# A change to a kernel

A Trainium2 kernel in raw Bass. Each change is traced through the code before it is run; then its result is given, and at the end why.

## The inputs

From the reference program:

~~~python
D_MODEL = 1024
BATCH = 1
SEQ = 1024
DEPTH = 1
CHUNK = 64
D_MIX = D_MODEL
M_HEADS = 4
M_WIDTH = D_MIX // 2
M_HEAD_DIM = M_WIDTH // M_HEADS
CONV_K = 4
A_HEAD_DIM = 64
A_WIDTH = D_MIX - M_WIDTH
A_HEADS = A_WIDTH // A_HEAD_DIM
A_KV_HEADS = 2
A_GROUPS = A_HEADS // A_KV_HEADS
WINDOW = 128
W_CHUNKS = WINDOW // CHUNK
REL_BUCKETS = 32
REL_MAX_DIST = 128
N_GROUPS = 4
EXPERTS_PER_GROUP = 4
N_EXPERTS = N_GROUPS * EXPERTS_PER_GROUP
TOP_K_INNER = 2
D_EXPERT = 512
RMS_EPS = 1e-6
PROJ_SIZES = (M_WIDTH, M_WIDTH, M_WIDTH, M_WIDTH, M_HEADS, M_HEADS,
              A_WIDTH, A_KV_HEADS * A_HEAD_DIM, A_KV_HEADS * A_HEAD_DIM)
PROJ_WIDTH = sum(PROJ_SIZES)
F_GATE_OFFSET = 4 * M_WIDTH + M_HEADS
kernel_name = "hymba_mlstm_swa_sink_hier_moe"
_drawn_inputs = setup_inputs
def setup_inputs(seed: int = 0) -> dict:
    key = jax.random.key(seed)
    ks = jax.random.split(key, 20)
    f32 = jnp.float32
    nrm = lambda k, shape, sc: jax.random.normal(k, shape, f32) * sc
    b_in = nrm(ks[2], (DEPTH, PROJ_WIDTH), 0.02)
    b_in = b_in.at[:, F_GATE_OFFSET:F_GATE_OFFSET + M_HEADS].add(jnp.linspace(3.0, 6.0, M_HEADS))
    return {
        "x": nrm(ks[0], (BATCH, SEQ, D_MODEL), 1.0),
        "norm_mix": 1.0 + nrm(ks[1], (DEPTH, D_MODEL), 0.02),
        "w_in": nrm(ks[3], (DEPTH, D_MODEL, PROJ_WIDTH), D_MODEL ** -0.5),
        "b_in": b_in,
        "conv_qk": nrm(ks[4], (DEPTH, CONV_K, 2 * M_WIDTH), CONV_K ** -0.5),
        "mlstm_norm": 1.0 + nrm(ks[5], (DEPTH, M_WIDTH), 0.02),
        "sinks": nrm(ks[6], (DEPTH, A_HEADS), 0.5),
        "rel_bias": nrm(ks[7], (REL_BUCKETS, A_HEADS), 0.5),
        "w_out": nrm(ks[8], (DEPTH, D_MIX, D_MODEL), D_MIX ** -0.5),
        "norm_ffn": 1.0 + nrm(ks[9], (DEPTH, D_MODEL), 0.02),
        "w_grp": nrm(ks[10], (DEPTH, D_MODEL, N_GROUPS), D_MODEL ** -0.5),
        "b_grp": nrm(ks[11], (DEPTH, N_GROUPS), 0.01),
        "w_er": nrm(ks[12], (DEPTH, D_MODEL, N_EXPERTS), D_MODEL ** -0.5),
        "b_er": nrm(ks[13], (DEPTH, N_EXPERTS), 0.01),
        "w_gate": nrm(ks[14], (DEPTH, N_EXPERTS, D_MODEL, D_EXPERT), D_MODEL ** -0.5),
        "w_up": nrm(ks[15], (DEPTH, N_EXPERTS, D_MODEL, D_EXPERT), D_MODEL ** -0.5),
        "w_down": nrm(ks[16], (DEPTH, N_EXPERTS, D_EXPERT, D_MODEL), D_EXPERT ** -0.5),
        "norm_final": 1.0 + nrm(ks[17], (D_MODEL,), 0.02),
    }
def setup_inputs(seed=0):
    import zlib
    import numpy as np
    out = dict(_drawn_inputs(seed))
    spreads = {}
    factors = {'mlstm_norm': 3.302,
     'sinks': 8.0,
     'b_grp': 15.47,
     'b_er': 20.486,
     'norm_final': 8.258,
     'norm_ffn': 3.346}
    for name, (base, spread) in spreads.items():
        noise = np.random.default_rng([zlib.crc32(name.encode()), seed]).standard_normal(out[name].shape)
        drawn = base * np.exp(spread * noise) if base else spread * noise
        out[name] = __import__('jax').numpy.asarray(drawn.astype(out[name].dtype))
    for name, factor in factors.items():
        out[name] = (out[name] * factor).astype(out[name].dtype)
    return out
~~~

## The kernel

This version passes the check below. Parts that the changes do not touch are left out, as marked.

~~~python
from contextlib import ExitStack
import numpy as np
import concourse.bass as bass
from concourse import mybir
P = 128
S = 1024
D = 1024
NT = S // P
KD = D // P
H = 4
QC = 64
NQ = S // QC
A_PAIRS = 4
NE = 16
# ... lines 15 to 17 left out
MAXU = 23
NU = 28
COLS = 128
# ... lines 21 to 28 left out
CONST = {}
# ... lines 30 to 33 left out
    CONST[_n] = (_at, _at + _w)
# ... lines 35 to 49 left out
    put("iota", np.tile(r, (P, 1)))
# ... lines 51 to 64 left out
def build(nc, x, norm_mix, w_in, b_in, conv_qk, mlstm_norm, sinks, rel_bias, w_out, norm_ffn,
          w_grp, b_grp, w_er, b_er, w_gate, w_up, w_down, norm_final, consts, out):
    fp32, f32r, i32 = mybir.dt.float32, mybir.dt.float32r, mybir.dt.int32
    ALU, ACT, AX = mybir.AluOpType, mybir.ActivationFunctionType, mybir.AxisListType
# ... lines 69 to 77 left out
    with ctx:
# ... lines 79 to 87 left out
        def at(name, offset, shape, dt=fp32):
            return nc.alloc_sbuf_tensor_at(name, shape, dt, offset=SLAB0 + offset)
# ... lines 90 to 95 left out
        ones = small("ones", [P, P])
# ... lines 97 to 111 left out
        fin = small("fin", [P, 4 * NT])
        tab = small("tab", [P, 3 * NU + 1], i32)
        idxcs = [small(f"idxc{i}", [P, 2], i32) for i in range(2)]
        idsc = small("idsc", [P, 2], i32)
# ... lines 116 to 122 stand in the diff
        GATE = H * VW
        vm_at = region(4 * NT * (GATE + 512))
        VM = at("VM", vm_at, [P, NT, GATE + 512])
        V1 = VM[:, :, 0:GATE].rearrange("p t (h w) -> p t h w", w=VW)
# ... lines 127 to 139 left out
        rowI, rowF, rowB, rowM, rowA, rowX, rowR = (
            at(n, qk_at + 4 * KB * i, [H, S])
            for i, n in enumerate(("rowI", "rowF", "rowB", "rowM", "rowA", "rowX", "rowR")))
# ... lines 143 to 154 left out
        arg, ptm, qs, kw, t1, sq, ibc = (
            at(n, akv_at + 2 * KB * i, [P, H, P])
            for i, n in enumerate(("arg", "ptm", "qs", "kw", "t1", "sq", "ibc")))
# ... lines 158 to 211 left out
        def tbuf(name, shape, dt=fp32):
            n = 4
            for s in shape[1:]:
                n *= s
            o = t_at[0]
            t_at[0] += -(-n // 32) * 32
            return at(name, o, shape, dt)
        v8 = tbuf("v8", [P, NT, 8])
        gmax = tbuf("gmax", [P, NT])
        ohs = tbuf("ohs", [P, 2, NT, NE])
        oh1, oh2 = ohs[:, 0, :, :], ohs[:, 1, :, :]
        mk = tbuf("mk", [P, NT, NE])
        cum = tbuf("cum", [P, NT + 1, NE])
        posr = tbuf("posr", [P, NT, 2])
        hii = tbuf("hii", [P, NT, 2], i32)
        lowf = tbuf("lowf", [P, NT, 2])
        colf = tbuf("colf", [P, NT, 2])
        tie = tbuf("tie", [P, 4])
        pen = tbuf("pen", [P, 4])
        tie16 = tbuf("tie16", [P, NE])
        elm = tbuf("elm", [P, NE])
        best = tbuf("best", [P, 3])
        prod = tbuf("prod", [P, 2, EARLY, NE])
        assert t_at[0] <= hn_at + 32 * KB
        t_at[0] = hn_at + 24 * KB
        comb = tbuf("comb", [P, NT, NE])
        part = tbuf("part", [P, NT, NE])
        dgl = tbuf("dgl", [P, NT, 4])
        gm = tbuf("gm", [P, 6, NT])
        who = tbuf("who", [P, COLS // 2, 2])
        padf = tbuf("padf", [P, COLS // 2, 2])
        ecol = tbuf("ecol", [P, COLS], i32)
# ... lines 244 to 253 stand in the diff
        fjunk = at("fjunk", qk_at + 48 * KB, [P, D])
        last_tile = at("last_tile", qk_at + 52 * KB, [P, D])
        rows_ = XGS[0]
        def tile_of(i):
            return VM[:, i, 0:D] if i < NT - 1 else last_tile[:, :]
# ... lines 259 to 265 left out
        PS = ctx.enter_context(nc.psum_tensor("PS", [P, 8, 512], fp32))
        def C(name, rows=P):
            lo, hi = CONST[name]
            return cst[0:rows, lo:hi]
        ident = C("ident")
# ... lines 271 to 278 left out
        s_mln = semaphore("s_mln")
# ... lines 280 to 285 left out
        s_nfin = semaphore("s_nfin")
# ... lines 287 to 291 left out
        s_sca = semaphore("s_sca")
# ... lines 293 to 329 left out
        s_tanh = semaphore("s_tanh")
# ... lines 331 to 370 left out
        s_tab = semaphore("s_tab")
        s_idx = semaphore("s_idx")
        s_ids = semaphore("s_ids")
        s_cnt = semaphore("s_cnt")
        s_uni = semaphore("s_uni")
# ... lines 376 to 381 left out
        s_idxc = semaphore("s_idxc")
        s_gath = (semaphore("s_gath"), s_mln)
        s_xt = semaphore("s_xt")
        s_xh = semaphore("s_xh")
        s_xl = semaphore("s_xl")
# ... lines 387 to 398 left out
        s_f4 = semaphore("s_f4")
# ... lines 400 to 458 left out
        def group_lo(dve, g):
            for h in range(2):
                dve.wait_ge(s_phi, 2 * g + h + 1)
                nc.vector.tensor_tensor(WP[:, g % 2, 4 * h:4 * h + 4, 1, :], wraw[:, h, :, :],
                                        WP[:, g % 2, 4 * h:4 * h + 4, 0, :].bitcast(fp32),
                                        ALU.subtract).then_inc(s_plo, 1)
# ... lines 465 to 490 left out
        def _(sp):
# ... lines 492 to 496 left out
            for g in range(NG):
# ... lines 498 to 510 left out
                if g == 1:
                    sp.wait_ge(s_rb, 1)
                    sp.dma_start(bias_rows, rbrow[:, :].unsqueeze(1).to_broadcast([8, QC, 192])).then_inc(s_bias, 16)
# ... lines 514 to 563 left out
            def load_piece(j, e):
                w, k0 = pieces[j]
                nk, width = (4, F) if j < 4 else (2, D)
                src = w[0, bass.ds(e, 1), :, :].rearrange("e (k p) n -> p (e k) n", p=P)[:, k0:k0 + nk, :]
# ... lines 568 to 578 left out
            store_acc(sp, NT - 2)
            store_acc(sp, NT - 1)
            sp.wait_ge(s_tab, 1)
            n_loop = sp.value_load(tab[0:1, 3 * NU:3 * NU + 1], min_val=NE - 2, max_val=MAXU - 1)
# ... lines 583 to 599 stand in the diff
            sp.wait_ge(s_wused, 6 * n_loop + 4 + SPLITS)
            sp.wait_ge(s_xt, 4 * n_loop + 8)
            sp.wait_ge(s_sca, 32 * n_loop + 64)
            for i in range(NT):
                sp.dma_start(tile_of(i), acc_dram[i * P:(i + 1) * P, :]).then_inc(s_vm[i], 16)
            for i in range(NT):
                sp.wait_ge(s_f4, i + 1)
# ... lines 607 to 612 stand in the diff
            pool.wait_ge(s_pw, 1)
            for i in range(NT):
                pool.wait_ge(s_ssq, i + 1)
                nc.gpsimd.tensor_scalar(stat[:, 8 + i:9 + i], stat[:, i:i + 1], 1.0 / D, EPS,
# ... lines 617 to 620 left out
            with nc.allow_non_contiguous_dma(reason="8 sinks"):
                for j in range(2):
                    for h2 in range(2):
                        src = bass.AP(sinks.tensor, sinks.offset + 2 * j + h2, [[0, QC], [4, 2]])
# ... lines 625 to 645 left out
            for h in range(2):
                pool.dma_start(acc_dram[S + P * h:S + P * h + P, :].rearrange("p (a n) -> p a n", n=P),
                               ones[:, :].unsqueeze(1).to_broadcast([P, D // P, P])).then_inc(s_sca, 16)
            pool.wait_ge(s_idx, 1)
            def settle(col):
                nc.gpsimd.tensor_tensor(stat[:, col:col + 1], stat[:, 32:33], stat[:, 32:33], ALU.add)
            def gather_half(hf, rows, par):
                nc.gpsimd.indirect_dma_start(
                    XGS[par][:, hf, :], None, xn_dram, bass.IndirectOffsetOnAxis(ap=rows[:, hf:hf + 1], axis=0)
                ).then_inc(s_gath[par], 16)
            def scatter_half(hf):
# ... lines 657 to 666 stand in the diff
            def gather_gates(rows):
                for hf in range(2):
                    nc.gpsimd.indirect_dma_start(
                        gt[:, hf:hf + 1], None, comb_dram, bass.IndirectOffsetOnAxis(ap=rows[:, hf:hf + 1], axis=0)
                    ).then_inc(s_gate, 16)
            gather_half(0, idx, 0)
            gather_half(1, idx, 0)
# ... lines 674 to 683 stand in the diff
            n_loop = pool.value_load(tab[0:1, 3 * NU:3 * NU + 1], min_val=NE - 2, max_val=MAXU - 1)
            def unit(u, par, more=1):
                here, following = column(u), column(u + 1)
# ... lines 687 to 693 stand in the diff
                        pool.dma_start(XGS[par][0:1, 1, :], xn_dram[0:1, :]).then_inc(s_gath[par], 16)
                pool.wait_ge(s_hb, 2 * u + 2)
                nc.gpsimd.tensor_copy(gixc[:, :], gix[:, bass.ds(following, 2)]).then_inc(s_idxc, 1)
                pool.wait_ge(s_idxc, 3 * u + 2 + more)
                settle(46)
                gather_gates(gixc)
                pool.wait_ge(s_sca, 32 * u + 32)
# ... lines 701 to 707 stand in the diff
                    scatter_half(1)
                with pool.If(filled < 1):
                    pool.dma_start(acc_dram[S + P:S + P + 1, :], YB[0:1, 1, :]).then_inc(s_sca, 16)
                if more:
                    pool.wait_ge(s_gath[par], 16 * u + 64)
                    settle(42)
                pool.wait_ge(s_ye, 2 * u + 4)
                settle(45)
                scatter_half(0)
            with pool.Fori(0, MAXU - 1, 2) as u:
                with pool.If(u < n_loop):
                    unit(u, 0)
                    unit(u + 1, 1)
            unit(n_loop, 0, more=0)
            at_last = column(n_loop + 1)
            pool.wait_ge(s_sca, 32 * n_loop + 64)
            settle(47)
            nc.gpsimd.tensor_copy(idsc[:, :], ids[:, bass.ds(at_last, 2)]).then_inc(s_idxc, 1)
            nc.gpsimd.tensor_copy(idxcs[0][:, :], idx[:, bass.ds(at_last, 2)]).then_inc(s_idxc, 1)
            pool.wait_ge(s_xt, 4 * n_loop + 4)
            settle(48)
            pool.wait_ge(s_idxc, 3 * n_loop + 5)
            settle(49)
            for hf in range(2):
                nc.gpsimd.indirect_dma_start(
                    rows_[:, hf, :], None, acc_dram, bass.IndirectOffsetOnAxis(ap=idxcs[0][:, hf:hf + 1], axis=0)
                ).then_inc(s_gath[0], 16)
# ... lines 735 to 737 left out
            pool.wait_ge(s_out0, 16 * NT // 2)
            pool.wait_ge(s_out1, 16 * NT // 2)
            for n, hf in enumerate((1, 0)):
                pool.wait_ge(s_f4, NT + n + 1)
# ... lines 742 to 749 stand in the diff
            act.dma_start(nmb[:, :], bcast(norm_mix, D)).then_inc(s_nmb, 16)
            for i in range(NT):
                act.wait_ge(s_xin[i], 16)
                if i >= 1:
# ... lines 754 to 767 left out
            A(rowX[:, :], rowX[:, :], ACT.Exp, scale=-1.0).then_inc(s_lf2, 1)
# ... lines 769 to 789 left out
            A(colE[:, :, :], colE[:, :, :], ACT.Exp, scale=-1.0).then_inc(s_cole, 1)
# ... lines 791 to 794 left out
            for j in range(33):
# ... lines 796 to 809 left out
                if j % 2 == 0:
# ... lines 811 to 818 left out
                    if 1 <= c <= 8:
                        act.wait_ge(s_conv, c)
                        dst_ = (kT if c <= 4 else qT)[:, (c - 1) % 4, :]
                        A(tb[:, :], dst_, ACT.Tanh, scale=0.5).then_inc(s_tanh, 1)
# ... lines 823 to 834 left out
                if j >= 25:
# ... lines 836 to 840 left out
                    A(tb[:, 0:512].rearrange("p (a b) -> p a b", a=2), vo[:, i, :, :], ACT.Tanh,
                      scale=0.5).then_inc(s_tanh, 1)
# ... lines 843 to 861 left out
            def hi_piece(u, d):
                later, j = TURN[d] if d else (0, 0)
                act.wait_ge(s_raw[j], 16 * (u + later) + 16)
                act.wait_ge(s_wused, 6 * u + d + 1)
                A(WH[:, d % SPLITS, :], RAW[:, j, :], ACT.Copy).then_inc(s_whi, 1)
# ... lines 867 to 897 left out
            def unit(u, par):
# ... lines 899 to 901 left out
                for hf in (1, 0):
                    A(SG[:, hf, :], PS[:, 2 * hf, :], ACT.Tanh, scale=0.5).then_inc(s_th, 1)
# ... lines 904 to 911 left out
                act.wait_ge(s_sca, 32 * u + 32)
                act.wait_ge(s_dn1, u + 1)
                for half in range(2):
                    last = A(YB[:, 1, 512 * half:512 * half + 512], PS[:, 1 + 2 * half, :], ACT.Copy, scale=0.5)
                last.then_inc(s_ye, 1)
                hi_piece(u, 8)
                act.wait_ge(s_wused, 6 * u + 7 + SPLITS)
                A(YB[:, 0, :], PS[:, 4:6, :].rearrange("p a b -> p (a b)"), ACT.Copy, scale=0.5).then_inc(s_ye, 1)
                hi_piece(u, 9)
            nc.scalar.sem_inc(s_ye, 2)
            hi_piece(0, 1)
# ... lines 923 to 925 left out
            hi_piece(0, 2)
# ... lines 927 to 931 left out
            hi_piece(0, 3)
            act.wait_ge(s_tab, 1)
            n_loop = act.value_load(tab[0:1, 3 * NU:3 * NU + 1], min_val=NE - 2, max_val=MAXU - 1)
            with act.Fori(0, MAXU - 1, 2) as u:
                with act.If(u < n_loop):
                    unit(u, 0)
                    unit(u + 1, 1)
            unit(n_loop, 0)
            u = n_loop + 1
            act.wait_ge(s_wused, 6 * u + 3 + SPLITS)
            for hf in (1, 0):
                A(SG[:, hf, :], PS[:, 2 * hf, :], ACT.Tanh, scale=0.5).then_inc(s_th, 1)
            def square(c, tile):
                if c >= 1:
# ... lines 946 to 954 stand in the diff
                square(i, tile_of(i))
            for n, hf in enumerate((1, 0)):
                act.wait_ge(s_fz, NT + n + 1)
                square(NT + n, rows_[:, hf, :])
        @block.vector
        def _(dve):
            V = nc.vector
            linked = [0]
            def link(ins):
                linked[0] += 1
                ins.then_inc(s_dve, 1)
                dve.wait_ge(s_dve, linked[0])
            def four(bank):
                return PS[:, bank, :].rearrange("p (a b) -> p a b", a=4)
            V.memset(ones[:, :], 1.0).then_inc(s_set, 1)
# ... lines 970 to 975 left out
            def evac_x(i):
                for n in (2 * i, 2 * i + 1):
                    dve.wait_ge(s_xhi, n + 1)
                    k = 4 * (n % 2)
                    V.tensor_tensor(HNL[:, k:k + 4, P * i:P * i + P], four(n % 4),
                                    HNH[:, k:k + 4, P * i:P * i + P].bitcast(fp32), ALU.subtract).then_inc(s_evd, 1)
            for i in range(NT):
# ... lines 983 to 989 left out
                if i == 6:
                    dve.wait_ge(s_wgh, 1)
                    V.tensor_tensor(gate_cols(1), wg8_if, gate_cols(0).bitcast(fp32),
                                    ALU.subtract).then_inc(s_wgl, 1)
# ... lines 994 to 1037 left out
            V.tensor_tensor(colW[:, :, :], colA[:, :, :], rbc[:, :, 2 * NT:3 * NT].rearrange("p h c -> p c h"),
                            ALU.subtract).then_inc(s_col, 1)
# ... lines 1040 to 1048 left out
            def output_lo(h):
                dve.wait_ge(s_woh, h + 1)
                V.tensor_tensor(WOL[:, 2 * h:2 * h + 2, :], wout[:, 4 + 2 * h:6 + 2 * h, :],
                                WOH[h][:, :, :].bitcast(fp32), ALU.subtract).then_inc(s_wol, 1)
            def attention_lo(c):
                dve.wait_ge(s_aqh, c + 1)
                V.tensor_tensor(AQL[:, :, c, :], aqT[:, :, c, :],
                                AQH[:, c % 2, :, :].rearrange("p (k j) w -> p k (j w)", k=2).bitcast(fp32),
                                ALU.subtract).then_inc(s_aql, 1)
            for j in range(33):
# ... lines 1059 to 1074 left out
                if j % 2 == 0:
                    if c < NQ:
# ... lines 1077 to 1087 left out
                        V.tensor_tensor(smx[:, 3, :], smx[:, 1, :], nsink[:, :], ALU.subtract).then_inc(s_att1, 1)
# ... lines 1089 to 1172 left out
            def onehots(ms):
                for m in ms:
                    c, r = m // 2, m % 2
                    V.tensor_scalar(low[:, m, :], C("iota"), lowf[:, c, r:r + 1], None, ALU.is_equal)
                    V.tensor_scalar(high[:, (m + 4) % (2 * NT), :], C("iota"), colf[:, c, r:r + 1],
                                    C("tokid")[:, c:c + 1], ALU.is_equal, ALU.mult).then_inc(s_oh, 1)
# ... lines 1179 to 1263 left out
            dve.wait_ge(s_cnt, 1)
            link(V.tensor_tensor(count, PS[0:NE, 2, 0:1], C("back", NE), ALU.add))
            link(V.tensor_scalar(acu[:, 0:4], C("sizes", NE), count, None, ALU.is_lt))
            V.tensor_reduce(units, acu[:, 0:4], AX.X, ALU.add).then_inc(s_uni, 1)
            dve.wait_ge(s_ix, 1)
            V.tensor_scalar(idx[:, 0:COLS], PS[:, 1, 0:COLS], -1.0, 0.0, ALU.add, ALU.max).then_inc(s_idx, 1)
            link(V.tensor_copy(who[:, :, :], PS[:, 1, 0:COLS].rearrange("p (u h) -> p u h", h=2)))
            def lo_piece(u, d):
                dve.wait_ge(s_whi, 6 * u + d + 1)
                V.tensor_tensor(WLS[d % SPLITS][:, :], RAW[:, TURN[d][1] if d else 0, :],
                                WH[:, d % SPLITS, :].bitcast(fp32), ALU.subtract).then_inc(s_wlo, 1)
            V.tensor_tensor(dgl[:, :, :], lg[:, :, 0:4], gmax[:, :].unsqueeze(2).to_broadcast([P, NT, 4]), ALU.subtract)
            V.tensor_tensor(gm[:, 0, :], v8[:, :, 1], v8[:, :, 0], ALU.subtract).then_inc(s_d1, 1)
            dve.wait_ge(s_cnt, 2)
            link(V.tensor_copy(first, PS[0:NE, 2, 1:2]))
            link(V.tensor_tensor(last_, first, units, ALU.add))
            link(V.scalar_tensor_tensor(ends, first, float(UNIT), count, ALU.mult, ALU.add))
            V.tensor_scalar(acu[:, 0:NU], C("u", NE), last_, None, ALU.is_ge)
            V.tensor_scalar(acu[:, 2 * NU:3 * NU], C("u", NE), last_, units, ALU.is_ge, ALU.mult)
            link(V.tensor_scalar(acu[:, NU:2 * NU], C("u", NE), first, None, ALU.is_ge))
            V.scalar_tensor_tensor(acu[:, NU:2 * NU], C("u128", NE), ends, acu[:, NU:2 * NU], ALU.is_lt, ALU.mult)
            V.tensor_copy(acu[:, 3 * NU:], units).then_inc(s_uni, 1)
            dve.wait_ge(s_d2, 2)
            link(V.tensor_reduce(gm[:, 2, :], dgl[:, :, :], AX.X, ALU.add))
# ... lines 1288 to 1290 left out
            V.tensor_tensor(comb[:, :, :], oh1[:, :, :], gm[:, 4, :].unsqueeze(2).to_broadcast([P, NT, NE]), ALU.mult)
            link(V.tensor_tensor(part[:, :, :], oh2[:, :, :], gm[:, 5, :].unsqueeze(2).to_broadcast([P, NT, NE]),
                                 ALU.mult))
            V.tensor_tensor(comb[:, :, :], comb[:, :, :], part[:, :, :], ALU.add).then_inc(s_cmb, 1)
            dve.wait_ge(s_cnt, 3)
            counts = PS[:, 2, 8:8 + 3 * NU + 1]
            link(V.tensor_scalar(tab[:, 0:NU], counts[:, 0:NU], float(NE - 1), None, ALU.min))
            V.tensor_copy(tab[:, NU:2 * NU], counts[:, NU:2 * NU])
# ... lines 1299 to 1349 stand in the diff
                                            ALU.is_equal, ALU.mult))
                V.scalar_tensor_tensor(ids[:, 0:COLS].rearrange("p (u h) -> p u h", h=2), who[:, :, :], -1.0,
                                       padf[:, :, :], ALU.add, ALU.add)
                link(V.tensor_scalar(ecol[:, :], C("iota"), 1.0 / 8, 1.0 / 16 - 0.5, ALU.mult, ALU.add))
                V.memset(idx[:, COLS:], 0)
                V.memset(gix[:, COLS:], 0)
                V.tensor_scalar(ids[:, COLS:], C("spare"), -1.0, None, ALU.add)
                V.scalar_tensor_tensor(gix[:, 0:COLS], idx[:, 0:COLS], float(NE), ecol[:, :],
                                       ALU.mult, ALU.add).then_inc(s_ids, 1)
            dve.wait_ge(s_tab, 1)
            n_loop = dve.value_load(tab[0:1, 3 * NU:3 * NU + 1], min_val=NE - 2, max_val=MAXU - 1)
            def last_lo_piece(u, d):
                dve.wait_ge(s_whi, 6 * u + d)
                V.tensor_tensor(WLS[d % SPLITS][:, :], RAW[:, TURN[d][1], :],
                                WH[:, d % SPLITS, :].bitcast(fp32), ALU.subtract).then_inc(s_wlo, 1)
            def x_lo(u, g, par):
                dve.wait_ge(s_xh, 4 * u + g + 1)
                V.tensor_tensor(XL[:, par, 2 * g:2 * g + 2, :], PS[:, 6 + g % 2, :].rearrange("p (a b) -> p a b", a=2),
                                XH[:, par, 2 * g:2 * g + 2, :].bitcast(fp32), ALU.subtract).then_inc(s_xl, 1)
            def hidden_lo(u, n, hf):
                dve.wait_ge(s_hhi, 2 * u + n + 1)
                V.tensor_tensor(HL[:, :, P * hf:P * hf + P], PS[:, 7 - hf, :].rearrange("p (a b) -> p a b", a=4),
                                HH[:, :, P * hf:P * hf + P].bitcast(fp32), ALU.subtract).then_inc(s_hlo, 1)
            def unit(u, par):
                x_lo(u + 1, 0, 1 - par)
                lo_piece(u, 4)
                for n, hf in enumerate((1, 0)):
# ... lines 1377 to 1379 left out
                x_lo(u + 1, 1, 1 - par)
# ... lines 1381 to 1385 left out
                x_lo(u + 1, 2, 1 - par)
# ... lines 1387 to 1389 left out
                x_lo(u + 1, 3, 1 - par)
                lo_piece(u, 5)
                hidden_lo(u, 0, 1)
                hidden_lo(u, 1, 0)
                for d in (6, 7, 8, 9):
# ... lines 1395 to 1409 stand in the diff
                    unit(u, 0)
                    unit(u + 1, 1)
            unit(n_loop, 0)
            u = n_loop + 1
            for n, hf in enumerate((1, 0)):
# ... lines 1415 to 1427 stand in the diff
            def variance(c):
                dve.wait_ge(s_f2a, c + 1)
                V.tensor_scalar(var_of(c), sum_of(c), 1.0 / D, EPS, ALU.mult, ALU.add).then_inc(s_fv, 1)
# ... lines 1431 to 1444 stand in the diff
                else:
                    dve.wait_ge(s_wused, 6 * u + 6 + SPLITS)
# ... lines 1447 to 1452 stand in the diff
        @block.tensor
        def _(pe):
            mm, tr = nc.tensor.matmul, nc.tensor.transpose
            pe.wait_ge(s_cst, 16)
            def split3(bank, ah, al, bh, bl, start, stop):
                mm(bank, ah, bh, start=start, stop=False)
                mm(bank, ah, bl, start=False, stop=False)
                return mm(bank, al, bh, start=False, stop=stop)
            def both(bank, i, w):
                for k in range(KD):
                    mm(bank, HNH[:, k, P * i:P * i + P], w[:, k, :, :], start=(k == 0), stop=False)
                    last = mm(bank, HNL[:, k, P * i:P * i + P], w[:, k, :, :], start=False, stop=(k == KD - 1))
                return last
            def job(n):
# ... lines 1467 to 1470 left out
                if kind == "x":
                    if b == 0:
                        pe.wait_ge(s_xs, a + 1)
                    for k in range(4):
                        last = tr(bank[:, P * k:P * k + P], xs[:, a % 2, P * (4 * b + k):P * (4 * b + k) + P], ident)
# ... lines 1476 to 1505 left out
            tr(PS[:, 4, 0:45], rows45[:, :], C("ident", 45)[:, 0:45]).then_inc(s_cols_ps, 1)
            pe.wait_ge(s_relt, 16)
            mm(PS[0:8, 5, 0:192], relt[:, :], C("onehot", 32), start=True, stop=True).then_inc(s_rb_ps, 1)
# ... lines 1509 to 1631 left out
            for s in range(NT + 3):
# ... lines 1633 to 1648 left out
                if s == NT + 1:
                    nc.tensor.sem_inc(s_wused, SPLITS)
# ... lines 1651 to 1663 left out
                if s < NT:
# ... lines 1665 to 1669 left out
                    for h in range(H):
                        mm(head_ps(1, h), ptm[:, h, :], V1[:, s, h, :], start=True, stop=False)
                        last = mm(head_ps(1, h), qs[:, h, :], Cst[:, h, :], start=False, stop=True)
                    last.then_inc(s_num, 1)
                    if s < NT - 1:
                        pe.wait_ge(s_kw, s + 1)
                        for h in range(H):
                            last = mm(head_ps(2, h), kw[:, h, :], V1[:, s, h, :], start=True, stop=True)
# ... lines 1678 to 1680 left out
                if s >= 3:
# ... lines 1682 to 1684 left out
                    for k in range(KD):
                        if c == NT - 1 and k == 4:
                            pe.wait_ge(s_rte, 2 * c + 2)
                        last = mm(PS[:, logits_bank(c), 0:20], xnT[:, k, :], wr[:, k, :],
# ... lines 1689 to 1694 left out
            rank(EARLY, NT - EARLY, 3)
            mm(PS[0:NE, 2, 0:1], cum[:, NT, :], ones[:, 0:1], start=True, stop=True).then_inc(s_cnt, 1)
            tables(range(2 * EARLY, 2 * NT)).then_inc(s_ix, 1)
            pe.wait_ge(s_uni, 1)
# ... lines 1699 to 1709 stand in the diff
                        last = tr(PS[:, 6 + g % 2, UNIT * k + P * hf:UNIT * k + P * hf + P],
                                  XGS[par][:, hf, P * (2 * g + k):P * (2 * g + k) + P], ident)
                last.then_inc(s_xt, 1)
            def gate_up(par, j, slot, hf, chunks=range(4)):
# ... lines 1714 to 1727 left out
            def hidden_transposes(u, n, hf):
                pe.wait_ge(s_hb, 2 * u + n + 1)
                pe.wait_ge(s_xl, 4 * u + n + 7)
                for f in range(4):
                    last = tr(PS[:, 7 - hf, P * f:P * f + P], HB[:, hf, P * f:P * f + P], ident)
                last.then_inc(s_htt, 1)
            def last_hidden(u, n, hf):
                pe.wait_ge(s_hb, 2 * u + n + 1)
# ... lines 1736 to 1754 stand in the diff
                with pe.If(second > 0):
                    gate_up(par, 3, 0, 1)
                pe.wait_ge(s_xl, 4 * u + 5)
                x_group(2, 1 - par)
                gate_up(par, 3, 0, 0).then_inc(s_wused, 1)
                pe.wait_ge(s_xl, 4 * u + 6)
# ... lines 1761 to 1763 left out
                with pe.If(next_second > 0):
# ... lines 1765 to 1771 left out
                with pe.If(second > 0):
# ... lines 1773 to 1777 left out
                down(4, 2, 0, 1).then_inc(s_wused, 1)
                pe.wait_ge(s_wlo, 6 * u + 7)
                with pe.If(second > 0):
                    down(5, 0, 1, 0)
# ... lines 1782 to 1789 stand in the diff
            pe.wait_ge(s_tab, 1)
# ... lines 1791 to 1805 stand in the diff
                    unit(u + 1, 1)
            unit(n_loop, 0)
            u, par = n_loop + 1, 1
            second = has_second(u)
            pe.wait_ge(s_ye, 2 * u + 1)
            pe.wait_ge(s_xl, 4 * u + 4)
            for j, slot in ((1, 1), (2, 2), (3, 0)):
                pe.wait_ge(s_wlo, 6 * u + j + 1)
                with pe.If(second > 0):
# ... lines 1815 to 1820 left out
            with pe.If(second > 0):
# ... lines 1822 to 1828 left out
            with pe.If(second > 0):
# ... lines 1830 to 1848 left out
~~~

## The check

Each version is built for the chip and then run in the instruction-level simulator with its race detector on. The run must end, and the outputs must be finite and agree with the reference within bounds. A version can fail by a data race, a semaphore race, a deadlock, NaN or inf, wrong values, a read of memory that it has not written, or a refusal by the build. The simulator fills memory that was never written with NaN and refuses most reads of bytes that still belong to an earlier tile.

## Change 1, to the kernel above

~~~diff
--- before.py
+++ after.py
@@ -116,7 +116,6 @@
         gixc = small("gixc", [P, 2], i32)
         gt = small("gt", [P, 2])
         cst_at = 0
-        tab2 = at("tab2", cst_at + 4 * (CONST["sel"][0] + 3 * (COLS + 8)), [P, 3 * NU + 1], i32)
         idx, ids, gix = (at(n, cst_at + 4 * (CONST["sel"][0] + (COLS + 8) * i), [P, COLS + 2], i32)
                          for i, n in enumerate(("idx", "ids", "gix")))
         VW = P + 1
@@ -244,10 +243,7 @@
         cs = tbuf("cs", [NE, 6])
         acu = tbuf("acu", [NE, 3 * NU + 1])
         kk_ = tbuf("kk_", [P, NU])
-        um = tbuf("um", [NU, 16])
-        uv = tbuf("uv", [NU, 3])
-        uw = tbuf("uw", [NU, NU])
-        ur = tbuf("ur", [NU, 3, NU])
+        idle_ = tbuf("idle_", [P, NU])
         assert t_at[0] <= hn_at + 28 * KB
         low = at("low", akv_at, [P, 2 * NT, P], f32r)
         high = at("high", akv_at + 8 * KB, [P, 2 * NT, P], f32r)
@@ -583,17 +579,16 @@
             sp.wait_ge(s_wlo, 1)
             load_piece(0, sp.value_load(tab[0:1, 1:2], min_val=0, max_val=NE - 1))
             sp.wait_ge(s_cmb, 1)
-            sp.wait_ge(s_tab, 2)
             sp.dma_start(comb_dram.rearrange("(t p e) o -> p t (e o)", p=P, e=NE), comb[:, :, :]).then_inc(s_cmbst, 16)
             with sp.Fori(0, MAXU - 1) as u:
                 with sp.If(u < n_loop):
-                    e1 = sp.value_load(tab2[0:1, bass.ds(u + 1, 1)], min_val=0, max_val=NE - 1)
-                    e2 = sp.value_load(tab2[0:1, bass.ds(u + 2, 1)], min_val=0, max_val=NE - 1)
+                    e1 = sp.value_load(tab[0:1, bass.ds(u + 1, 1)], min_val=0, max_val=NE - 1)
+                    e2 = sp.value_load(tab[0:1, bass.ds(u + 2, 1)], min_val=0, max_val=NE - 1)
                     for d in range(1, 7):
                         later, j = TURN[d]
                         sp.wait_ge(s_wlo, 6 * u + d + 1)
                         load_piece(j, e2 if later else e1)
-            e1 = sp.value_load(tab2[0:1, bass.ds(n_loop + 1, 1)], min_val=0, max_val=NE - 1)
+            e1 = sp.value_load(tab[0:1, bass.ds(n_loop + 1, 1)], min_val=0, max_val=NE - 1)
             for d in (1, 2, 3, 5, 6):
                 sp.wait_ge(s_wlo, 6 * n_loop + d + 1)
                 load_piece(TURN[d][1], e1)
@@ -607,6 +602,8 @@
                 sp.dma_start(out2d[i * P:(i + 1) * P, :], tile_of(i)).then_inc((s_out0, s_out1)[i % 2], 16)
             sp.wait_ge(s_out0, 16 * NT // 2)
             sp.wait_ge(s_out1, 16 * NT // 2)
+            sp.wait_ge(s_sca, 32 * n_loop + 96)
+            nc.sync.sem_inc(s_f4, 1)
         @block.gpsimd
         def _(pool):
             nc.gpsimd.memset(stat[:, 32:40], -0.5).then_inc(s_pw, 1)
@@ -657,10 +654,10 @@
                 nc.gpsimd.indirect_dma_start(
                     acc_dram, bass.IndirectOffsetOnAxis(ap=idsc[:, hf:hf + 1], axis=0), YB[:, hf, :], None,
                     compute_op=ALU.add).then_inc(s_sca, 16)
-            def column(u, tab=tab2):
+            def column(u):
                 return pool.value_load(tab[0:1, bass.ds(u + 2 * NU, 1)], min_val=0, max_val=COLS)
-            def gather(u, n, par, tab=tab2):
-                nc.gpsimd.tensor_copy(idxcs[par][:, :], idx[:, bass.ds(column(u, tab), 2)]).then_inc(s_idxc, 1)
+            def gather(u, n, par):
+                nc.gpsimd.tensor_copy(idxcs[par][:, :], idx[:, bass.ds(column(u), 2)]).then_inc(s_idxc, 1)
                 pool.wait_ge(s_idxc, n)
                 settle(41)
                 gather_half(0, idxcs[par], par)
@@ -674,10 +671,9 @@
             pool.wait_ge(s_acc, 16 * NT)
             pool.wait_ge(s_xn, NT + 1)
             pool.wait_ge(s_tab, 1)
-            gather(1, 1, 1, tab)
+            gather(1, 1, 1)
             gather_half(1, idxcs[1], 1)
             pool.wait_ge(s_ids, 1)
-            pool.wait_ge(s_tab, 2)
             pool.wait_ge(s_cmbst, 16)
             gather_gates(gix)
             pool.dma_start(nfin, bcast(norm_final, D)).then_inc(s_nfin, 16)
@@ -687,7 +683,7 @@
                 if more:
                     pool.wait_ge(s_xt, 4 * u + 4)
                     gather(u + 2, 3 * u + 2, par)
-                    second = pool.value_load(tab2[0:1, bass.ds(u + 2 + NU, 1)], min_val=0, max_val=1)
+                    second = pool.value_load(tab[0:1, bass.ds(u + 2 + NU, 1)], min_val=0, max_val=1)
                     with pool.If(second > 0):
                         gather_half(1, idxcs[par], par)
                     with pool.If(second < 1):
@@ -701,7 +697,7 @@
                 nc.gpsimd.tensor_copy(idsc[:, :], ids[:, bass.ds(here, 2)]).then_inc(s_idxc, 1)
                 pool.wait_ge(s_idxc, 3 * u + 3 + more)
                 settle(43)
-                filled = pool.value_load(tab2[0:1, bass.ds(u + NU, 1)], min_val=0, max_val=1)
+                filled = pool.value_load(tab[0:1, bass.ds(u + NU, 1)], min_val=0, max_val=1)
                 pool.wait_ge(s_ye, 2 * u + 3)
                 settle(44)
                 with pool.If(filled > 0):
@@ -742,8 +738,6 @@
                 nc.gpsimd.indirect_dma_start(
                     out2d, bass.IndirectOffsetOnAxis(ap=idsc[:, hf:hf + 1], axis=0), rows_[:, hf, :], None,
                     bounds_check=S - 1, oob_is_err=False).then_inc(s_sca, 16)
-            pool.wait_ge(s_sca, 32 * n_loop + 96)
-            settle(50)
         @block.scalar
         def _(act):
             A = nc.scalar.activation
@@ -946,9 +940,9 @@
                     act.wait_ge(s_f2a, c)
                 A(fjunk[:, :], tile, ACT.Square, accum_out=sum_of(c)).then_inc(s_f2a, 1)
             hi_piece(u, 5)
-            hi_piece(u, 6)
             for i in range(NT):
                 if i == 2:
+                    hi_piece(u, 6)
                     hidden_hi(u, 0, 1)
                     hidden_hi(u, 1, 0)
                 act.wait_ge(s_vm[i], 32)
@@ -1299,51 +1293,12 @@
             half_ = hii[:, 0, 0:1]
             link(V.tensor_scalar(half_, counts[:, 3 * NU:], 0.5, -0.75, ALU.mult, ALU.add))
             V.tensor_scalar(tab[:, 3 * NU:], half_, 2.0, None, ALU.mult)
+            V.tensor_scalar(idle_[:, :], C("u"), counts[:, 3 * NU:], float(COLS), ALU.is_ge, ALU.mult)
             link(V.scalar_tensor_tensor(kk_[:, :], counts[:, 2 * NU:3 * NU], -1.0, C("u"), ALU.mult, ALU.add))
             link(V.scalar_tensor_tensor(kk_[:, :], tab[:, 0:NU], 4.0, kk_[:, :], ALU.mult, ALU.add))
-            V.tensor_scalar(tab[:, 2 * NU:3 * NU], kk_[:, :], 2.0, float(COLS - 2), ALU.mult, ALU.min).then_inc(s_tab, 1)
-            q, rank_, a_, b_, key, fixed, pos_ = (um[:, i:i + w] for i, w in
-                                                  ((0, 4), (4, 1), (5, 1), (6, 1), (7, 1), (8, 1), (9, 1)))
-            expert_, second_, column_ = (uv[:, i:i + 1] for i in range(3))
-            number = C("tokid", NU)[:, 0:1]
-            def order_values():
-                dve.wait_ge(s_cnt, 4)
-                link(V.tensor_copy(q, PS[0:NU, 4, 0:4]))
-                V.tensor_copy(second_, q[:, 1:2]).then_inc(s_uni, 1)
-                link(V.tensor_scalar(expert_, q[:, 0:1], float(NE - 1), None, ALU.min))
-                link(V.scalar_tensor_tensor(column_, q[:, 2:3], -1.0, number, ALU.mult, ALU.add))
-                link(V.scalar_tensor_tensor(column_, expert_, 4.0, column_, ALU.mult, ALU.add))
-                link(V.tensor_scalar(pos_, number, q[:, 3:4], 1000.0, ALU.is_gt, ALU.mult))
-                link(V.tensor_tensor(column_, column_, pos_, ALU.add))
-                link(V.tensor_scalar(column_, column_, float(COLS // 2 + 1), -1.0, ALU.min, ALU.add))
-                link(V.tensor_scalar(fixed, number, -2.5, 0.0, ALU.add, ALU.min))
-                V.scalar_tensor_tensor(fixed, fixed, 100.0, pos_, ALU.mult, ALU.add)
-            def order_keys():
-                dve.wait_ge(s_cnt, 5)
-                dve.wait_ge(s_uni, 3)
-                link(V.tensor_copy(rank_, PS[0:NU, 4, 4:5]))
-                V.scalar_tensor_tensor(a_, rank_, -1.0, number, ALU.mult, ALU.add)
-                link(V.scalar_tensor_tensor(b_, rank_, 2.0, number, ALU.mult, ALU.subtract))
-                link(V.scalar_tensor_tensor(b_, b_, 1.5, second_, ALU.add, ALU.mult))
-                link(V.tensor_tensor(key, a_, b_, ALU.add))
-                link(V.tensor_tensor(key, key, fixed, ALU.add))
-                V.tensor_scalar(uw[:, :], C("ident", NU)[:, 0:NU], key, None, ALU.mult).then_inc(s_uni, 1)
-            def order_places():
-                dve.wait_ge(s_cnt, 6)
-                link(V.tensor_scalar(ur[:, 0, :], PS[0:NU, 4, 8:8 + NU], key, None, ALU.is_lt))
-                link(V.tensor_reduce(pos_, ur[:, 0, :], AX.X, ALU.add))
-                link(V.tensor_scalar(uw[:, :], C("iota", NU)[:, 0:NU], pos_, None, ALU.is_equal))
-                V.tensor_tensor(ur[:, :, :], uw[:, :].unsqueeze(1).to_broadcast([NU, 3, NU]),
-                                uv[:, :].unsqueeze(2).to_broadcast([NU, 3, NU]), ALU.mult).then_inc(s_uni, 1)
-            def ordered_table():
-                dve.wait_ge(s_cnt, 7)
-                V.tensor_copy(tab2[:, 0:2 * NU], PS[:, 5, 0:2 * NU])
-                V.tensor_copy(tab2[:, 3 * NU:], tab[:, 3 * NU:])
-                V.tensor_scalar(tab2[:, 2 * NU:3 * NU], PS[:, 5, 2 * NU:3 * NU], 2.0, None,
-                                ALU.mult).then_inc(s_tab, 1)
-            order_values()
+            link(V.tensor_tensor(kk_[:, :], kk_[:, :], idle_[:, :], ALU.add))
+            V.tensor_scalar(tab[:, 2 * NU:3 * NU], kk_[:, :], 2.0, float(COLS), ALU.mult, ALU.min).then_inc(s_tab, 1)
             lo_piece(0, 0)
-            order_keys()
             def scatter_rows():
                 link(V.scalar_tensor_tensor(padf[:, :, :], who[:, :, :], 0.0,
                                             C("spare").unsqueeze(1).to_broadcast([P, COLS // 2, 2]),
@@ -1395,15 +1350,13 @@
                     lo_piece(u, d)
             x_lo(0, 0, 0)
             x_lo(0, 1, 0)
-            order_places()
             lo_piece(0, 1)
-            x_lo(0, 2, 0)
-            x_lo(0, 3, 0)
-            ordered_table()
             scatter_rows()
             dve.wait_ge(s_ids, 1)
             dve.wait_ge(s_cmbst, 16)
             lo_piece(0, 2)
+            x_lo(0, 2, 0)
+            x_lo(0, 3, 0)
             lo_piece(0, 3)
             with dve.Fori(0, MAXU - 1, 2) as u:
                 with dve.If(u < n_loop):
@@ -1415,13 +1368,13 @@
                 dve.wait_ge(s_th, 2 * u + n + 1)
                 V.scalar_tensor_tensor(HB[:, hf, :], SG[:, hf, :], 1.0, PS[:, 2 * hf, :],
                                        ALU.add, ALU.mult).then_inc(s_sil, 1)
+            last_lo_piece(u, 5)
             dve.wait_ge(s_sil, 2 * u + 2)
             dve.wait_ge(s_gate, 32 * u + 32)
             dve.wait_ge(s_wused, 6 * u + 4 + SPLITS)
             for hf, bank in ((1, 3), (0, 1)):
                 V.scalar_tensor_tensor(HB[:, hf, :], HB[:, hf, :], gt[:, hf:hf + 1], PS[:, bank, :],
                                        ALU.mult, ALU.mult).then_inc(s_hb, 1)
-            last_lo_piece(u, 5)
             hidden_lo(u, 0, 1)
             hidden_lo(u, 1, 0)
             last_lo_piece(u, 6)
@@ -1431,14 +1384,7 @@
             def scale(c, tile):
                 dve.wait_ge(s_f3, c + 1)
                 V.scalar_tensor_tensor(tile, tile, rstd_of(c), nfin, ALU.mult, ALU.mult).then_inc(s_f4, 1)
-            dve.wait_ge(s_nfin, 16)
-            variance(0)
-            for c in range(NT):
-                if c + 1 < NT:
-                    variance(c + 1)
-                scale(c, tile_of(c))
-            dve.wait_ge(s_gath[0], 16 * n_loop + 64)
-            for n, hf in enumerate((1, 0)):
+            def last_rows(n, hf):
                 if hf:
                     dve.wait_ge(s_dn1, u + 1)
                     y = PS[:, 1:4:2, :]
@@ -1447,6 +1393,16 @@
                     y = PS[:, 4:6, :]
                 row = rows_[:, hf, :].rearrange("p (a b) -> p a b", a=2)
                 V.scalar_tensor_tensor(row, y, 0.5, row, ALU.mult, ALU.add).then_inc(s_fz, 1)
+            dve.wait_ge(s_nfin, 16)
+            variance(0)
+            for c in range(NT):
+                if c == 6:
+                    dve.wait_ge(s_gath[0], 16 * n_loop + 64)
+                    last_rows(0, 1)
+                    last_rows(1, 0)
+                if c + 1 < NT:
+                    variance(c + 1)
+                scale(c, tile_of(c))
             for n, hf in enumerate((1, 0)):
                 variance(NT + n)
                 scale(NT + n, rows_[:, hf, :])
@@ -1699,11 +1655,6 @@
             mm(PS[0:NE, 2, 1:2], C("tri", NE)[:, 0:NE], cs[:, 1:2], start=True, stop=True).then_inc(s_cnt, 1)
             pe.wait_ge(s_uni, 2)
             mm(PS[:, 2, 8:8 + 3 * NU + 1], ones[0:NE, :], acu[:, :], start=True, stop=True).then_inc(s_cnt, 1)
-            for i in range(3):
-                mm(PS[0:NU, 4, i:i + 1], acu[:, NU * i:NU * i + NU], ones[0:NE, 0:1], start=True, stop=True)
-            mm(PS[0:NU, 4, 3:4], ones[0:NE, 0:NU], acu[:, 3 * NU:], start=True, stop=True).then_inc(s_cnt, 1)
-            pe.wait_ge(s_uni, 3)
-            mm(PS[0:NU, 4, 4:5], C("tri", NU)[:, 0:NU], uv[:, 1:2], start=True, stop=True).then_inc(s_cnt, 1)
             def x_group(g, par):
                 for k in range(2):
                     for hf in range(2):
@@ -1736,19 +1687,18 @@
                 for f in range(4):
                     last = tr(PS[:, 7 - hf, P * f:P * f + P], HB[:, hf, P * f:P * f + P], ident)
                 last.then_inc(s_htt, 1)
-            def has_second(u, tab=tab2):
+            def has_second(u):
                 return pe.value_load(tab[0:1, bass.ds(u + NU, 1)], min_val=0, max_val=1)
             def unit(u, par):
                 second, next_second = has_second(u), has_second(u + 1)
                 pe.wait_ge(s_ye, 2 * u + 1)
                 for j in (1, 2):
-                    if j == 2:
-                        pe.wait_ge(s_xl, 4 * u + 4)
                     pe.wait_ge(s_wlo, 6 * u + j + 1)
                     with pe.If(second > 0):
                         gate_up(par, j, j, 1)
                     gate_up(par, j, j, 0).then_inc(s_wused, 1)
                     if j == 1:
+                        pe.wait_ge(s_xl, 4 * u + 4)
                         pe.wait_ge(s_gath[1 - par], 16 * u + 48)
                     x_group(j - 1, 1 - par)
                 pe.wait_ge(s_wlo, 6 * u + 4)
@@ -1782,8 +1732,6 @@
                     down(5, 0, 1, 1)
                 down(5, 0, 0, 0).then_inc(s_dn1, 1)
                 down(5, 0, 0, 1).then_inc(s_wused, 1)
-            pe.wait_ge(s_uni, 4)
-            mm(PS[0:NU, 4, 8:8 + NU], ones[0:NU, 0:NU], uw[:, :], start=True, stop=True).then_inc(s_cnt, 1)
             pe.wait_ge(s_gath[0], 32)
             x_group(0, 0)
             x_group(1, 0)
@@ -1791,15 +1739,11 @@
             n_loop = pe.value_load(tab[0:1, 3 * NU:3 * NU + 1], min_val=NE - 2, max_val=MAXU - 1)
             pe.wait_ge(s_xl, 2)
             pe.wait_ge(s_wlo, 1)
-            with pe.If(has_second(0, tab) > 0):
+            with pe.If(has_second(0) > 0):
                 gate_up(0, 0, 0, 1)
             gate_up(0, 0, 0, 0).then_inc(s_wused, 1)
-            pe.wait_ge(s_uni, 5)
-            mm(PS[:, 5, 0:3 * NU], ones[0:NU, :], ur[:, :, :].rearrange("p a b -> p (a b)"),
-               start=True, stop=True).then_inc(s_cnt, 1)
             x_group(2, 0)
             x_group(3, 0)
-            pe.wait_ge(s_tab, 2)
             with pe.Fori(0, MAXU - 1, 2) as u:
                 with pe.If(u < n_loop):
                     unit(u, 0)
~~~

### Trace

1. The diff, hunk by hunk.
- `tab2` (i32, in the constants area) goes.
- `um`, `uv`, `uw`, `ur` go; `idle_` [P, NU] comes.
- SP drops `s_tab` 2 and reads experts from `tab`.
- SP ends with a wait on `s_sca` and an increment of `s_f4`; Pool loses the same wait and `settle(50)`.
- Pool reads `tab` for columns and second-half flags, and drops `s_tab` 2.
- ACT moves `hi_piece(u, 6)` behind two squares.
- DVE adds `idle_`, caps the column at COLS, and drops four ordering functions (`s_uni` 3 to 5, `s_cnt` 4 to 7, banks 4 and 5).
- DVE moves `x_lo(0, 2)` and `x_lo(0, 3)` behind `lo_piece(0, 2)`.
- DVE moves `last_lo_piece(u, 5)` up, and the last rows into the tile loop at c = 6.
- PE drops its ordering matmuls and `s_tab` 2, and moves the `s_xl` wait from j = 2 to j = 1.

2. Semaphore counts left after the removals. `s_cnt` now gets 3 increments and the printed DVE waits are 1, 2, 3. `s_uni` gets 2 (`units`, then the copy into `acu`), and PE waits 1 and 2. `s_tab` gets 1; each printed wait for 2 (SP, Pool, PE) is gone. No orphaned wait is printed.

3. Is the new table right? For unit u of expert e, `kk_` = u − first + 4e, and the column is twice that: at most 2·(60+3) = 126, below COLS = 128. For an idle unit u ≥ T, `idle_` adds 128 to u − T + 60, and the cap gives 128. `idx[:, 128:130]` and `gix[:, 128:130]` are memset to 0, and `ids[:, 128:130]` is spare − 1; all three tiles are COLS + 2 wide, and `column` allows max COLS. Those writes precede the `s_ids` increment that Pool awaits before any slice at a `column` value but unit 1's early gather.

4. Which units run? `half_` = round(T/2 − 0.75). T = 16 gives 7, n_loop = 14, units 0 to 15. T = 17 gives 8, n_loop = 16, units 0 to 17, with 17 idle. T = 15 gives n_loop = 14, with unit 15 idle. An idle unit is therefore only the last, whose rows go out through `bounds_check=S - 1` and are dropped when spare. Its expert is min(…, 15), legal. Its second flag is 0, because 256u + 128 exceeds every `ends`.

5. May an arbitrary unit come last, now that nothing sorts them? The last unit's tokens are gathered from `acc_dram` after `s_sca` 32·n_loop + 64, the initial 32 plus 32 for each of n_loop + 1 units. So the token's other expert has been added already, and a token occurs once within an expert. Order does not affect the values beyond rounding.

6. `idle_` legality. Input `C("u")` is in SBUF, the scalar is a [P,1] slice of PSUM, and the output is SBUF fp32. The Trainium skill's Vector page mentions a pointer scalar in PSUM as a case that exists. Its first read follows two linked instructions, so the writer has finished. The four removed tiles took 64 + 32 + 128 + 352 bytes against 128 now, so the assert on 28 KB is easier. PE's next use of bank 2, `gate_up(0, 0, 0, 1)`, stands behind `s_tab` 1, which follows all reads of `counts`.

7. PE start. Is anything else guarded by the lost `s_uni` 4 wait before `x_group(0, 0)`? It now starts after `s_uni` 2 and `s_gath[0]` 32, while DVE may still compute `comb`. Printed DVE lines in that gap read only bank 2 in PSUM. ACT's XH write may come earlier; XH's address is in the omitted lines, so an overlap with `ohs` cannot be judged from here.

8. First loop trip, for deadlock. PE: `gate_up(0)` raises `s_wused` to SPLITS + 1, then `x_group(2)` and `x_group(3)`. Slots 1, 2, 0 for j = 1, 2, 3 give SPLITS = 3. Unit 0 waits `s_wlo` 2, which `lo_piece(0, 1)` supplies, then `s_xl` 4. DVE reaches `x_lo(0, 2)` after `scatter_rows`, `s_cmbst` and `lo_piece(0, 2)`. The last needs `s_whi` 3, hence `s_wused` 3, present from the initial increment. `s_cmbst` comes from SP after `s_wlo` 1 and `s_cmb` 1. No cycle is printed; ACT lines 923 to 925 and 927 to 931 are omitted.

9. Does `x_group(0, 1)` overwrite bank 6 before `x_lo(0, 2)` has read group 2? The old guard was `s_tab` 2. The new one is `pe.wait_ge(s_xl, 4 * u + 4)` inside `if j == 1`, before `x_group(j - 1, 1 - par)`: at u = 0 it wants 4, so both late reads are finished. j = 2 keeps its needed ordering, since the wait precedes it. At u = 7 it wants 32: 4 initial plus 4 from each of units 0 to 6. At the last loop unit the same formula holds.

10. Tail weights, u = n_loop + 1. `s_whi` stands at 4 + 6u, then `hi_piece(u, 5)` makes 6u + 5 and `hi_piece(u, 6)` 6u + 6, matching the waits of `last_lo_piece`. `hi_piece(u, 5)` awaits `s_wused` 6u + 6, meaning slot 2's j = 2 read is done, so the earlier write to `WLS[2]` is ordered. DVE then awaits 6u + 7 from j = 3, which needs `s_wlo` 6u + 4 only, already supplied. No cycle.

11. ACT now squares tiles 0 and 1 before piece 6. Those await `s_vm[i]` 32, from SP loads gated on units up to n_loop and not on piece 6. Could `fjunk` overlap the RAW piece still to be read? DVE's `last_lo_piece(u, 6)` read that piece unordered with squares in the passing version too, which would have been flagged; the move opens no new pair.

12. `last_rows` at c = 6. `s_gath[0]` is 32 + 16·n_loop + 32, equal to the wait. `s_dn1` u + 1 and `s_wused` 6u + 9 come from PE after both hidden halves and pieces 5 and 6. DVE issued its parts before this loop; ACT does its own at i = 2 without awaiting DVE's c = 6. SP needs scale(6) only for an output store, and the gather does not need that store. Both rows precede `variance(NT)`, and `s_fz` keeps its order.

13. End. `s_sca` reaches 32n + 96 only after both last scatters, which were issued after `s_f4` NT + 1 and NT + 2. SP's added `s_f4` increment thus follows every printed wait on it, so no wait can be met by it. The output DMAs are still awaited by a queue.

14. Weighing. The riskiest new access is `x_group(0, 1)` into bank 6 without `s_tab` 2; the moved `s_xl` wait closes it. The idle column 128 is backed by the memsets. What stays open is omitted aliasing and the earlier XH write. The forecast is a pass.

Verdict before the run: it passes the check (chance of passing: 80 in 100).

### Result

The version passed the check. It also gave the right result on a Trainium2 chip.

## Why change 1 passed

A near version failed with a data race:

~~~text
PsumBankConflict: PSUM bank conflict (core 0): Activation READ(PS) and the earlier PE WRITE(PS) both use PSUM bank 6, partitions 0-31, and nothing orders them: the earlier instruction is PE instruction #2517 and engine Activation is only synchronized with PE instructions through #2497.
Prior Instruction I-6917 :  PE Matmult out=[dt.float32@PS_set+3456:[[4096, 128], [1, 128]]] in=[dt.float32@cst_49_set:[[1319, 128], [1, 128]], dt.float32@XG1_137_set+1152:[[2048, 128], [1, 128]]] start_tensor_calc=True stop_tensor_calc=True is_transpose=True tile_size=(128, 128) tile_position=(0, 0)  update:S[s_xt]++1
[cut]
~~~

From that version to this one:

~~~diff
--- before.py
+++ after.py
@@ -1694,6 +1694,4 @@
                 pe.wait_ge(s_ye, 2 * u + 1)
                 for j in (1, 2):
-                    if j == 2:
-                        pe.wait_ge(s_xl, 4 * u + 4)
                     pe.wait_ge(s_wlo, 6 * u + j + 1)
                     with pe.If(second > 0):
@@ -1701,4 +1699,5 @@
                     gate_up(par, j, j, 0).then_inc(s_wused, 1)
                     if j == 1:
+                        pe.wait_ge(s_xl, 4 * u + 4)
                         pe.wait_ge(s_gath[1 - par], 16 * u + 48)
                     x_group(j - 1, 1 - par)
~~~

The weakest place is the first entry to PE's `unit(0, 0)`. Before it, `x_group(2, 0)` fills bank 6, and `x_group(0, 1)` then writes bank 6 again for the next unit. The old guard was `pe.wait_ge(s_tab, 2)`: `ordered_table()` stood behind `x_lo(0, 2, 0)` and `x_lo(0, 3, 0)`. The change removes that wait and moves both reads later.

What replaces it is `pe.wait_ge(s_xl, 4 * u + 4)` under `if j == 1`, ahead of `x_group(j - 1, 1 - par)`. At u = 0 it wants 4. Each `x_lo` first waits `s_xh`, so `s_xl` at 4 implies that ACT's reads are finished too.

The near version had this wait at j = 2, after `x_group(0, 1)`. Its message names a PE transpose from `XG1_137_set+1152` into `PS_set+3456`. That is 1024 + 128, so g = 0, k = 1, hf = 1, and 3072 + 384, in bank 6, which is `x_group(0, 1)`. The ACT read is likely the XH copy of group 2. Later units were covered in both versions, because `hidden_transposes` of the preceding unit waits up to `s_xl` 4u + 4.

The PSUM page states the rule: two engines on one bank and quadrant must be ordered, reads included.

The trace in hindsight. The forecast was right. Step 9 decided it: it named the lost `s_tab` guard and closed it with the moved `s_xl` wait. It spoke only of the `x_lo` reads; the ACT read in the message is covered through `s_xh`. Steps 7, 8 and 11 rest partly on left-out lines: the addresses of XH, `fjunk` and RAW, and ACT's prologue. Step 11 also closes by saying a race "would have been flagged" in the earlier version, which argues from the passing code. The simulator pass settles these doubts for its run; the chip result shows only that the output came out right there. The counts in steps 9, 10, 12 and 13 recompute as written.

To carry over. When a wait is removed and reads of a PSUM bank are moved later, find the first write that reuses the bank, loop entry included, and check that a wait covering both readers stands before it in the writer's queue.
